# A change to a kernel

A Trainium2 kernel in Tile. Each change is traced through the code before it is run; then its result is given, and at the end why.

## The inputs

From the reference program:

~~~python
D_MODEL = 1024
BATCH = 1
SEQ = 1024
DEPTH = 1
GRID_W = 64
CTX_LEN = 256
N_DIR = 2
DN_HEADS = 4
DN_HEAD_DIM = 128
DN_WIDTH = DN_HEADS * DN_HEAD_DIM
DN_CHUNK = 64
SHORT_CONV = 3
S5_WIDTH = 512
S5_GROUP = 16
S5_GROUPS = S5_WIDTH // S5_GROUP
S5_STATE = 64
D_FF = 2816
FFN_CONV = 3
N_BRANCH = 2
N_MOD = 6
RMS_EPS = 1e-6
L2_EPS = 1e-6
IN_SIZES = (DN_WIDTH, DN_WIDTH, DN_WIDTH, DN_WIDTH, N_DIR * DN_HEADS, N_DIR * DN_HEADS, S5_WIDTH, D_MODEL, D_MODEL)
IN_COLS = 4 * DN_WIDTH + 2 * N_DIR * DN_HEADS + S5_WIDTH + N_BRANCH * D_MODEL
kernel_name = "hybrid_gdn_s5_convffn_block"
~~~

The reference program's inputs, by name, type and shape:

~~~text
x: float32 [1, 1024, 1024]
c: float32 [1, 1024]
ctx: float32 [1, 256, 1024]
c_ctx: float32 [1024]
w_ada: float32 [1, 1024, 6144]
b_ada: float32 [1, 6144]
norm1_w: float32 [1, 1024]
w_in: float32 [1, 1024, 4624]
dn_conv_w: float32 [1, 3, 1536]
dn_a_log: float32 [1, 2, 4]
dn_dt_bias: float32 [1, 2, 4]
dn_norm_w: float32 [1, 128]
w_a_out: float32 [1, 512, 1024]
s5_a_re: float32 [1, 2, 32, 64]
s5_a_im: float32 [1, 2, 32, 64]
s5_log_step: float32 [1, 2, 32]
s5_b_re: float32 [1, 2, 32, 64, 16]
s5_b_im: float32 [1, 2, 32, 64, 16]
s5_c_re: float32 [1, 2, 32, 16, 64]
s5_c_im: float32 [1, 2, 32, 16, 64]
s5_d: float32 [1, 512]
w_glu: float32 [1, 512, 1024]
b_glu: float32 [1, 1024]
w_b_out: float32 [1, 512, 1024]
w_o: float32 [1, 1024, 1024]
norm2_w: float32 [1, 1024]
w_up: float32 [1, 1024, 5632]
ffn_conv_w: float32 [1, 3, 3, 5632]
w_down: float32 [1, 2816, 1024]
norm_f_w: float32 [1024]
~~~

## The kernel

This version passes the check below. Parts that the changes do not touch are left out, as marked.

~~~python
from contextlib import ExitStack, nullcontext
from itertools import chain
import concourse.bass as bass
import concourse.tile as tile
from concourse import mybir
F32 = mybir.dt.float32
F32R = mybir.dt.float32r
F16 = mybir.dt.float16
BF16 = mybir.dt.bfloat16
AF = mybir.ActivationFunctionType
OP = mybir.AluOpType
PSUM = bass.MemoryType.PSUM
DRAM = bass.MemoryType.DRAM
D = 1024
T = 1024
TC = 256
TA = T + TC
KT = D // 128
NH = 4
NCH = TA // 128
NCX = TC // 128
FF = 2816
NFT = 2 * FF // 128
C_Q, C_K, C_V, C_Z, C_BA, C_U, C_G7, C_G8 = 0, 512, 1024, 1536, 2048, 2064, 2576, 3600
EPS = 1e-6
LATE_GATES = 4
TWO_PI_PARTS = (6.28125, 0.0019350051879882812, 3.019916050561733e-07)
def r32(ap):
    return ap.bitcast(F32)
class Banks:
    def __init__(self, pool, bufs):
        self.pool, self.bufs = pool, bufs
    def tile(self, shape, dt, tag, name):
        return self.pool.tile(shape, dt, tag=tag, name=name, bufs=self.bufs[tag])
class Zones:
    def __init__(self, where):
        self.where, self.pools = where, {}
    def tile(self, shape, dt, name, tag=None, bufs=1):
        return self.pools[self.where[tag or name]].tile(shape, dt, tag=tag or name, name=name, bufs=bufs)
DELTA_ZONES = {n: z for z, names in {
# ... lines 41 to 45 left out
class Kernel:
    def __init__(self, tc, ins, out, stack):
        self.tc, self.nc, self.ins, self.out, self.es = tc, tc.nc, ins, out, stack
        self.dbg = {}
        self.flip = 0
    def pool(self, name, bufs=1, **kw):
        return self.es.enter_context(self.tc.tile_pool(name=name, bufs=bufs, **kw))
    def tap(self, name, ap):
        if name in self.dbg:
            self.nc.sync.dma_start(self.dbg[name], ap)
    def copy(self, out, in_):
        self.flip ^= 1
        if self.flip:
            self.nc.scalar.copy(out, in_)
        else:
            self.nc.vector.tensor_copy(out, in_)
    def transpose(self, out, in_):
        k = in_.shape[0]
        self.nc.tensor.transpose(out, in_, self.ident[:k, :k])
    def rsqrt(self, pool, out, in_, mul, add, name):
        n = in_.shape[1]
        t = pool.tile([128, n], F32, name=name)
        self.nc.gpsimd.tensor_scalar(out=t, in0=in_, scalar1=mul, scalar2=add, op0=OP.mult, op1=OP.add)
        self.nc.gpsimd.tensor_tensor(out=out, in0=t, in1=self.mhalf[:, :n], op=OP.pow)
    def consts(self):
        nc = self.nc
        c = self.cpool = self.pool("const")
        cm = c.tile([128, 3, 128], F32, name="cm")
        nc.sync.dma_start(cm, self.ins["consts"][:, 0:3, :])
        self.ident, self.m_le, self.m_ge = (cm[:, i, :] for i in range(3))
        self.mhalf = c.tile([128, 64], F32, name="mhalf")
        nc.gpsimd.memset(self.mhalf, -0.5)
        self.ones = c.tile([128, 128], F32, name="ones")
        nc.vector.memset(self.ones, 1.0)
    def rows_to_cols(self, pool, ps, parts, name):
        nc = self.nc
        n = sum(p.shape[0] for p in parts)
        rows = pool.tile([128, 128], F32, name="rows")
        at = 0
# ... lines 85 to 87 left out
        tp = ps.tile([128, 512], F32, tag="tp", name="rc_ps")
        self.transpose(tp[:, :n], rows[:n, :])
        cols = self.cpool.tile([128, n], F32, name=name)
        nc.vector.tensor_copy(cols, tp[:, :n])
        return cols
    def startup(self, p, s5):
# ... lines 94 to 100 left out
        th = p.tile([128, 16], F32, name="th")
        nc.scalar.activation(th, colA[:, 0:16], AF.Tanh, scale=0.5)
        nc.vector.tensor_scalar(out=th, in0=th, scalar1=0.5, scalar2=0.5, op0=OP.mult, op1=OP.add)
        self.sT = self.cpool.tile([128, KT, 2], F32, name="sT")
        for r in range(2):
            nc.vector.tensor_mul(self.sT[:, :, r], th[:, r * 8:r * 8 + 8], colA[:, r * 8:r * 8 + 8])
        mods = [ps.tile([128, 512], F32, tag=("big" if i < 2 else "dl"), name="mods") for i in range(4)]
        xnT = p.tile([128, KT, TA], F32, name="xnT")
        ss = p.tile([128, NCH], F32, name="ss")
        rs = p.tile([128, NCH], F32, name="rs")
        next(s5)
        with self.tc.tile_pool(name="p0t", bufs=1, reuse_waits="tile") as tmp:
            todo = [(h, k) for h in range(2) for k in range(KT)]
            for i in range(NCH):
                src = ins["x"][0, i * 128:(i + 1) * 128, :] if i < 8 else ins["ctx"][0, (i - 8) * 128:(i - 7) * 128, :]
                xt = tmp.tile([128, D], F32, name="xt", bufs=4)
                nc.sync.dma_start(xt, src)
                sq = tmp.tile([128, D], BF16, name="sq")
# ... lines 119 to 121 left out
                for g in range(2):
                    tp = ps.tile([128, 4, 128], F32, tag="tp", name="xtp")
# ... lines 124 to 128 left out
                for h, k in todo[(8 * i) // 5:(8 * i + 8) // 5]:
                    wa = tmp.tile([128, D], F32, name="wa", bufs=5)
# ... lines 131 to 134 left out
        mcp = ps.tile([128, 16, 2], F32, tag="tp", name="mcp")
        for b in range(4):
            mrow = p.tile([2, 512], F32, name="mrow")
# ... lines 138 to 140 left out
        modc = p.tile([128, 16, 2], F32, name="modc")
        nc.vector.tensor_add(modc, mcp, colA[:, 24:40, None].to_broadcast([128, 16, 2]))
        am = p.tile([128, 8, 2], F32, name="am")
# ... lines 144 to 147 left out
    def modulate(self, p, xnT, am, modc):
        nc = self.nc
        self.hl = [None, None]
        for i in (1, 0):
            hp = self.es_hl[i].enter_context(self.tc.tile_pool(name="hl%d" % i, bufs=1, side="right", reuse_waits="tile"))
            self.hl[i] = [hp.tile([128, KT, 512], F32R, name="hl%d_%s" % (i, e)) for e in ("hi", "lo")]
        self.hc = [self.hcq.tile([128, KT, TC], F32R, tag="hcq", name="hc_" + e, bufs=2) for e in ("hi", "lo")]
# ... lines 155 to 162 left out
    def late_cols(self, p):
        ins = self.ins
        b_ada = ins["b_ada"].rearrange("o (r p) -> (o r) p", p=128)
        self.colB = self.rows_to_cols(p, self.ps, [
            ins["dn_conv_w"].rearrange("o t (r p) -> (o t r) p", p=128),
            ins["dn_norm_w"],
            ins["norm2_w"].rearrange("o (r p) -> (o r) p", p=128),
            b_ada[16:40, :],
            ins["b_glu"].rearrange("o (r p) -> (o r) p", p=128)], "colB")
        self.dnw = self.colB[:, 36:37]
    def w_tile(self, src, kt, eng=None, own=None):
        nc = self.nc
        m = src.shape[1]
        raw = self.wp.tile([128, KT, 128], F32, name="w_raw", bufs=2)
        nc.sync.dma_start(raw[:, :kt, :m], src.rearrange("(k p) m -> p k m", p=128))
        p, tag, bufs = own or (self.wp, "w", 2)
        hi = p.tile([128, KT, 128], F32R, tag=tag + "_hi", name="w_hi", bufs=bufs)
        lo = p.tile([128, KT, 128], F32R, tag=tag + "_lo", name="w_lo", bufs=bufs)
        self.rounded = nc.scalar.copy(hi[:, :kt, :m], raw[:, :kt, :m]).ins
        self.lowered = (eng or nc.gpsimd).tensor_sub(lo[:, :kt, :m], raw[:, :kt, :m], r32(hi[:, :kt, :m])).ins
        return hi, lo
    def gemm3(self, out, w, h, kt, m=128, sl=slice(None)):
        nc = self.nc
        n = 0
        for k in range(kt):
            for a, b in ((0, 0), (0, 1), (1, 0)):
                nc.tensor.matmul(out, lhsT=w[a][:, k, :m], rhs=h[b][k][:, sl] if isinstance(h[b], list) else h[b][:, k, sl], start=(n == 0), stop=(n == 3 * kt - 1))
                n += 1
    def proj(self, col, m=128, ctx=True, parts=3):
        w = self.w_tile(self.ins["w_in"][0, :, col:col + m], KT)
        units = [(self.hl[0], 512), (self.hl[1], 512)]
        if ctx:
            units.append((self.hc, 256))
        for i, (h, n) in enumerate(units[:parts]):
            ps = self.ps.tile([128, 512], F32, tag="big", name="pj")
            self.gemm3(ps[:m, :n], w, h, KT, m)
            yield i, ps[:m, :n]
    def cmul(self, e, outr, outi, ar, ai, br, bi, t):
        e1, e2 = e
        e1.tensor_mul(t[0], ar, br)
        e2.tensor_mul(t[1], ai, bi)
        e1.tensor_mul(t[2], ar, bi)
        e2.tensor_mul(t[3], ai, br)
        e1.tensor_sub(outr, t[0], t[1])
        e2.tensor_add(outi, t[2], t[3])
    def s5_setup(self, sp, tmp):
        nc, ins, ps = self.nc, self.ins, self.ps
        v = nc.vector
        G = 32
        car = tmp.tile([32, 2, 2, 64], F32, name="car")
        nc.sync.dma_start(car[:, 0], ins["s5_a_re"].rearrange("o r g n -> g (o r) n"))
        nc.sync.dma_start(car[:, 1], ins["s5_a_im"].rearrange("o r g n -> g (o r) n"))
        st = tmp.tile([128, G], F32, name="st")
        for r in range(2):
            nc.sync.dma_start(st[r * 64:(r + 1) * 64, :], ins["s5_log_step"][0, r:r + 1, :].to_broadcast([64, G]))
        ap = ps.tile([128, 512], F32, tag="dl", name="a_ps")
        for i in range(2):
            self.transpose(ap[:, i * G:(i + 1) * G], car[:, i].rearrange("g r n -> g (r n)"))
        a = tmp.tile([128, 2, G], F32, name="a")
        v.tensor_copy(a, ap[:, :2 * G].rearrange("p (i g) -> p i g", g=G))
        def t(name, *shape):
            return tmp.tile([128] + list(shape or (G,)), F32, name="s5" + name)
        def exp(x):
            k, r, q = t("ek"), t("er"), t("eq")
            b = tmp.tile([128, G], mybir.dt.int32, name="s5eb")
            v.tensor_scalar(out=x, in0=x, scalar1=-88.0, scalar2=88.0, op0=OP.max, op1=OP.min)
            v.tensor_scalar(out=k, in0=x, scalar1=1.4426950408889634, scalar2=12582912.0, op0=OP.mult, op1=OP.add)
            v.tensor_scalar_add(k, k, -12582912.0)
            v.scalar_tensor_tensor(out=r, in0=k, scalar=-0.693359375, in1=x, op0=OP.mult, op1=OP.add)
            v.scalar_tensor_tensor(out=r, in0=k, scalar=2.12194440e-4, in1=r, op0=OP.mult, op1=OP.add)
            horner(q, r, [1 / 40320.0, 1 / 5040.0, 1 / 720.0, 1 / 120.0, 1 / 24.0, 1 / 6.0, 0.5, 1.0])
            v.tensor_scalar(out=b, in0=k, scalar1=8388608.0, scalar2=1065353216.0, op0=OP.mult, op1=OP.add)
            v.scalar_tensor_tensor(out=x, in0=q, scalar=1.0, in1=b.bitcast(F32), op0=OP.add, op1=OP.mult)
        def horner(out, x, coef):
            v.tensor_scalar_mul(out, x, coef[0])
            for k in coef[1:]:
                v.scalar_tensor_tensor(out=out, in0=out, scalar=k, in1=x, op0=OP.add, op1=OP.mult)
# ... lines 240 to 244 left out
        def reduce(x):
            k = t("red")
            v.tensor_scalar(out=k, in0=x, scalar1=0.15915494309189535, scalar2=12582912.0, op0=OP.mult, op1=OP.add)
            v.tensor_scalar_add(k, k, -12582912.0)
            for c in TWO_PI_PARTS:
                v.scalar_tensor_tensor(out=x, in0=k, scalar=-c, in1=x, op0=OP.mult, op1=OP.add)
# ... lines 251 to 298 left out
        self.s5_rho = sp.tile([128, G], F32, name="s5_rho")
# ... lines 300 to 303 left out
        def ts(*shape):
            n = 1
            for d in shape:
                n *= d
            names = "abc"[:len(shape)]
            pat = "p (" + " ".join(names) + ") -> p " + " ".join(names)
            return [x[:, :n].rearrange(pat, **dict(zip(names, shape))) for x in scr]
        vv = (v, v)
        def bc(x, n):
            return x[:, :, None].to_broadcast([128, G, n])
# ... lines 314 to 318 left out
        cld = tmp.tile([128, 2, 4, 2, 64], F32, name="cld")
        bld = tmp.tile([32, 2, 2, 1024], F32, name="bld")
# ... lines 321 to 325 left out
        self.s5_d = sp.tile([16, G], F32, name="s5_d")
        nc.sync.dma_start(self.s5_d, ins["s5_d"].rearrange("o (g q) -> q (o g)", q=16))
        self.s5_msk = sp.tile([128, 192], F32, name="s5_msk")
        nc.sync.dma_start(self.s5_msk, ins["s5_reset"])
        bb = tmp.tile([128, 2, G, 16], F32, name="bb")
        for i in range(2):
            bp = ps.tile([128, 16, G], F32, tag="dl", name="b_ps")
# ... lines 333 to 335 left out
        self.s5_c = sp.tile([128, 2, G, 16], F32, name="s5_c")
        for i in range(2):
            cp = ps.tile([128, 4, 128], F32, tag="dl", name="c_ps")
# ... lines 339 to 343 left out
        self.s5_bb = sp.tile([128, 2, G, 16], F32, name="s5_bb")
# ... lines 345 to 358 left out
        self.s5_w = sp.tile([128, 2, G, 28], F32, name="s5_w")
# ... lines 360 to 364 left out
        self.s5_ph = sp.tile([128, 2, G, 8], F32, name="s5_ph")
        pg = tmp.tile([128, 2, G, 8], F32, name="pg")
# ... lines 367 to 371 left out
        self.s5_pg = sp.tile([128, 2, G, 8], F32, name="s5_pg")
        self.cmul(vv, self.s5_pg[:, 0], self.s5_pg[:, 1], pg[:, 0], pg[:, 1], bc(wr[:, 0], 8), bc(wi[:, 0], 8), ts(G, 8))
    def s5_half(self, p, hb, uc, ux, ysb):
# ... lines 375 to 378 left out
        t4 = [p.tile([128, 768], F32, name="s5t%d" % i) for i in range(4)]
        def outer(outr, outi, xr, xi, yr, yi, n, m, eng):
            t = [x[:, :4 * n * m].rearrange("p (g i q) -> p g i q", g=4, i=n) for x in t4]
            a, b = [x[:, :, :, None].to_broadcast([128, 4, n, m]) for x in (xr, xi)]
            c, d = [x[:, :, None, :].to_broadcast([128, 4, n, m]) for x in (yr, yi)]
            self.cmul(eng, outr, outi, a, b, c, d, t)
        vg = (v, g_)
        ph, pg, cc, bb, w = self.s5_ph, self.s5_pg, self.s5_c, self.s5_bb, self.s5_w
        hh = p.tile([128, 2, 4, 8, 16], F32, name="s5h")
        gg = p.tile([128, 2, 4, 8, 16], F32, tag="s5r", name="s5g", bufs=2)
        for out, x, y, first, second in ((hh, ph, cc, v.tensor_add, v.tensor_sub),
                                         (gg, pg, bb, v.tensor_sub, v.tensor_add)):
            t = [p.tile([128, 4, 8, 16], F32, name="s5o%d" % i) for i in range(2)]
# ... lines 392 to 399 left out
        tt = p.tile([128, 2, 768], F32, name="s5tt")
# ... lines 401 to 403 left out
        rho = p.tile([128, 4, 192], F32, name="s5rho")
        g_.tensor_tensor(rho, self.s5_msk[:, None, :].to_broadcast([128, 4, 192]),
                         self.s5_rho[:, gs, None].to_broadcast([128, 4, 192]), op=OP.mult)
        gt = p.tile([128, 2, 4, 128], F32, name="s5gt")
        for i in range(2):
            tp = ps.tile([128, 4, 128], F32, tag="tp", name="g_ps")
# ... lines 410 to 412 left out
        u = p.tile([128, 4, 192], F32, name="s5u")
        for k in range(2):
            tp = ps.tile([128, 512], F32, tag="tp", name="u_ps")
# ... lines 416 to 422 left out
        e_sb = p.tile([16, 4, 240], F32, tag="s5r", name="s5e", bufs=2)
        dd = p.tile([16, 4, 16], F32, name="s5dd")
        g_.tensor_tensor(dd, self.s5_d[:, gs, None].to_broadcast([16, 4, 16]),
                         self.ident[0:16, None, 0:16].to_broadcast([16, 4, 16]), op=OP.mult)
        ef = ps.tile([128, 512], F32, tag="dl", name="ef_ps")
        eb = ps.tile([128, 512], F32, tag="dl", name="eb_ps")
        for k in range(4):
            g = g0 + k
            for i in range(2):
                for rows, out, lo in ((slice(0, 64), ef, 0), (slice(64, 128), eb, 1)):
                    nc.tensor.matmul(out[0:16, k * 112:(k + 1) * 112], lhsT=bb[rows, i, g, :],
                                     rhs=hh[rows, i, k, lo:lo + 7, :].rearrange("p i q -> p (i q)"),
# ... lines 435 to 443 left out
        tm = p.tile([128, 4, 128], F32, name="s5tm")
# ... lines 445 to 448 left out
        for k in range(2):
            ks = slice(2 * k, 2 * k + 2)
            sp_ = []
            for i in range(2):
                s = ps.tile([128, 512], F32, tag="dl", name="s_ps")
# ... lines 454 to 464 left out
        zo = p.tile([128, 2, 770], F32, name="s5zo")
# ... lines 466 to 473 left out
        x = p.tile([128, 2, 4, 128], F32, tag="s5r", name="s5x", bufs=2)
# ... lines 475 to 483 left out
        yp = ps.tile([128, 4, 128], F32, tag="dl", name="y_ps")
# ... lines 485 to 492 left out
    def u_proj(self, p, u_d):
        for ct in range(4):
            for i, pj in self.proj(C_U + ct * 128):
                n = pj.shape[1]
                t = p.tile([128, 512], F32, tag="gth", name="ust", bufs=2)
                self.copy(t[:, :n], pj)
                self.nc.sync.dma_start(u_d[ct][:, i * 512:i * 512 + n], t[:, :n])
            yield
    def s5(self, p, u_d, y_d, up):
        nc, ps = self.nc, self.ps
        for ct in range(4):
            ut = p.tile([128, TA], F32, name="s5ut")
            nc.sync.dma_start(ut, u_d[ct])
            uc = p.tile([128, 8, 8, 16], F32, name="s5uc")
            ux = p.tile([32, 8, 8, 16], F32, name="s5ux")
            for k in range(2):
                for src, dst, n in ((ut[:, 0:T], uc, 128), (ut[:, T:TA], ux, 32)):
                    tp = ps.tile([128, 4, 128], F32, tag="tp", name="u1_ps")
# ... lines 511 to 514 left out
            ysb = p.tile([128, 8, 8, 16], F32, name="s5y")
            for h in range(2):
                self.s5_half(p, 2 * ct + h, uc, ux, ysb)
            yt = p.tile([128, 128, 8], F32, name="s5yt")
            for k in range(2):
                tp = ps.tile([128, 4, 128], F32, tag="tp", name="y1_ps")
# ... lines 521 to 526 left out
    def gates(self, p, g7_d, g8_d):
        nc = self.nc
        for col, dst in ((C_G8, g8_d), (C_G7, g7_d)):
            for ct in range(8):
                late = col == C_G7 and ct >= 8 - LATE_GATES
                for i, pj in self.proj(col + ct * 128, ctx=False, parts=1 if late else 2):
                    th = p.tile([128, 512], F32, tag="gth", name="gth", bufs=2)
                    nc.scalar.activation(th, pj, AF.Tanh, scale=0.5)
                    nc.sync.dma_start(dst[ct][:, i * 512:(i + 1) * 512], th)
    def late_gates(self, d, g7_d, banks, tags):
        nc = self.nc
        for ct in range(8 - LATE_GATES, 8):
            c0 = C_G7 + ct * 128
            w = self.w_tile(self.ins["w_in"][0, :, c0:c0 + 128], KT, nc.vector)
            pg = self.ps.tile([128, 512], F32, tag=banks[ct % 2], name="pg")
            self.gemm3(pg, w, self.hl[1], KT)
            th = d.tile([128, 512], F32, tag=tags[ct % 2], name="gth")
            nc.scalar.activation(th, pg, AF.Tanh, scale=0.5)
            nc.sync.dma_start(g7_d[ct][:, 512:], th)
    def z_proj(self, d, z_d, i, banks, tags):
        nc = self.nc
        for ct in range(4):
            c0 = C_Z + ct * 128
            w = self.w_tile(self.ins["w_in"][0, :, c0:c0 + 128], KT, (None, nc.vector)[i])
            pz = self.ps.tile([128, 512], F32, tag=banks[ct % 2], name="pz")
            self.gemm3(pz, w, self.hl[i], KT)
            th = d.tile([128, 512], F32, tag=tags[ct % len(tags)], name="zth")
            nc.scalar.activation(th, pz, AF.Tanh, scale=0.5)
            nc.vector.scalar_tensor_tensor(out=th, in0=th, scalar=1.0, in1=pz, op0=OP.add, op1=OP.mult)
            nc.sync.dma_start(z_d[ct][:, i * 512:(i + 1) * 512], th)
            yield
    def decay_setup(self, tmp):
# ... lines 559 to 561 left out
        bat = tmp.tile([16, TA], F32, name="bat")
        for i, pj in self.proj(C_BA, 16):
            self.copy(bat[:, i * 512:i * 512 + pj.shape[1]], pj)
        bp = ps.tile([128, NCH, 16], F32, tag="tp", name="ba_ps")
# ... lines 566 to 568 left out
        self.beta = p.tile([128, NCH, 8], F32, name="beta")
# ... lines 570 to 573 left out
        prm = tmp.tile([128, 2, 8], F32, name="dprm")
# ... lines 575 to 577 left out
        x = tmp.tile([128, NCH, 8], F32, name="dx")
        v.tensor_add(x, bp[:, :, 8:16], prm[:, 1, None, :].to_broadcast([128, NCH, 8]))
        e, s, y = (tmp.tile([128, NCH, 8], F32, name="d" + n) for n in "esy")
# ... lines 581 to 591 left out
        g = tmp.tile([128, NCH, 8], F32, name="dg")
        v.scalar_tensor_tensor(out=g, in0=x, scalar=-1.0, in1=prm[:, 0, None, :].to_broadcast([128, NCH, 8]),
                               op0=OP.mult, op1=OP.mult)
        self.g_hl = [p.tile([128, NCH, 8], F32R, name="dg_hi"), p.tile([128, NCH, 8], F32R, name="dg_lo")]
        v.tensor_copy(self.g_hl[0], g)
        v.tensor_sub(self.g_hl[1], g, r32(self.g_hl[0]))
        self.mr = [p.tile([128, 128], F32R, name="mgt_r"), p.tile([128, 128], F32R, name="mlt_r")]
        ms = tmp.tile([128, 2, 128], F32, name="dmask")
# ... lines 600 to 602 left out
        dp = ps.tile([128, 3, NCH, 8], F32, tag="tp", name="dec_ps")
        for r in range(2):
            hs = slice(4 * r, 4 * r + 4)
            for k, m in enumerate(((self.m_le, ms[:, 0], self.ones), (self.m_ge, ms[:, 1], self.ones))[r]):
                nc.tensor.matmul(dp[:, k, :, hs], lhsT=m, rhs=g[:, :, hs], start=True, stop=True)
        self.dec = p.tile([128, 3, NCH, 8], F32, name="dec")
        nc.scalar.activation(self.dec, dp, AF.Exp)
        self.egn = p.tile([128, NCH, 8], F32, name="egn")
        v.tensor_scalar_mul(self.egn, self.dec[:, 0], -1.0)
    def qkv(self, cv, side, z, early):
# ... lines 613 to 616 left out
        for c in (5, 6, 4, 7, 0, 1, 3, 8, 2, 9):
            for d, n in ((self.kT, "kT"), (self.ktok, "ktok"), (self.vtok, "vtok")):
                d[c] = self.kv.tile([128, NH, 128], F32, name="%s%d" % (n, c))
        self.qT = [None, None]
        W = TA + 4
        raws = [cv.tile([128, W], F32, name="cvraw%d" % i) for i in range(2)]
# ... lines 623 to 626 left out
        def segs(what):
            return ((0, TC), (TC + 2, W - 2))[what == "q":]
        def project(n, what, h):
# ... lines 630 to 632 left out
            for i, pj in self.proj(col, ctx=what != "q"):
                at = TC + 3 + i * 512 if i < 2 else 1
                nc.scalar.copy(raw[:, at:at + pj.shape[1]], pj)
            c = cv.tile([128, W - 2], F32, name="cvc", bufs=2)
            o0 = segs(what)[0][0]
# ... lines 638 to 648 left out
        def groups(what):
            return ((0, 2), (2, 6), (6, 10))[what == "q":]
        def tokens(what, h, c):
            out = []
            for c0, c1 in groups(what):
                m = c1 - c0
                tp = ps.tile([128, 4, 128], F32, tag="tp", name="kq_ps")
# ... lines 656 to 662 left out
                ss = cv.tile([128, 4], F32, name="kss", bufs=2)
                sq = cv.tile([128, 128], F32, name="ksq")
                for k in range(m):
                    nc.scalar.activation(sq, tp[:, k, :], AF.Square, accum_out=ss[:, k:k + 1])
                rs = cv.tile([128, 4], F32, name="krs", bufs=2)
# ... lines 668 to 677 left out
        def back(what, h, dsts):
            if what == "q" and h % 2 == 0:
                self.qT[h // 2] = self.hcq.tile([128, 2, NCH - NCX, 128], F32, tag="hcq", name="qT%d" % (h // 2), bufs=2)
            for (c0, c1), dst in zip(groups(what), dsts):
                tq = ps.tile([128, 4, 128], F32, tag="tp", name="kqT_ps")
                for k in range(c1 - c0):
                    self.transpose(tq[:, k, :], dst[k])
                if what == "q":
                    self.copy(self.qT[h // 2][:, h % 2, c0 - NCX:c1 - NCX, :], tq[:, :c1 - c0])
                    continue
                for k in range(c1 - c0):
                    self.copy(self.kT[c0 + k][:, h, :], tq[:, k])
# ... lines 690 to 706 left out
    def delta_setup(self, p):
        nc, ins = self.nc, self.ins
        lv = p.tile([128, 2, 5, 128], F16, name="lvl")
        nc.sync.dma_start(lv[:, 0], ins["lvl_f"][:, 0:5, :])
        nc.sync.dma_start(lv[:, 1], ins["lvl_b"][:, 0:5, :])
        self.lvl = lv
        self.blocks = {}
        self.ident16 = p.tile([128, 128], F16, name="ident16")
        nc.vector.tensor_copy(self.ident16, self.ident)
        self.nident16 = p.tile([128, 128], F16, name="nident16")
        nc.vector.tensor_scalar_mul(self.nident16, self.ident, -1.0)
    def block(self, p, name):
        if name not in self.blocks:
            self.blocks[name] = p.tile([128, 2 * NH, 128], F16, name=name)
            self.nc.vector.memset(self.blocks[name], 0.0)
        return self.blocks[name]
    def turn(self, p, n, shape, dt, name, own, spare):
        if n < own + 2:
            k = n % own
        else:
            k = (own, *range((own + 2) % own, own), *range((own + 2) % own))[(n - own - 2) % (own + 1)]
        if k < own:
            return p.tile(shape, dt, name="%s_%d" % (name, k), tag="%s_%d" % (name, k))
        return self.kv.tile(shape, dt, name="%s_%d" % (name, k), tag=spare)
    def delta_u(self, n, cs, tile, tag):
        nc, ps = self.nc, self.ps
        v, g_ = nc.vector, nc.gpsimd
        def b3(x):
            return x[:, :, None].to_broadcast([128, NH, 128])
        def bank():
            return ps.tile([128, NH, 128], F32, tag=tag, name="dps")
        u = tile([128, 2 * NH, 128], F32, "u32", n)
        ats = []
        for r in range(2):
            c = cs[r]
            hs = slice(4 * r, 4 * r + 4)
            sp = bank()
            for i in range(2):
                gm = tile([128, NH, 128], F32R, "gm%d" % i, n)
# ... lines 746 to 753 left out
            for out, cmp in ((es, OP.is_gt), (ei, OP.is_ge)):
                if cmp == OP.is_gt or c >= NCX:
                    g_.affine_select(out=out, in_=ei, pattern=[[0, NH], [sg, 128]], base=0, channel_multiplier=-sg,
                                     compare_op=cmp, fill=0.0)
            kp = bank()
            for h in range(NH):
                nc.tensor.matmul(kp[:, h, :], lhsT=self.kT[c][:, h, :], rhs=self.kT[c][:, h, :], start=True, stop=True)
# ... lines 761 to 766 left out
    def delta_pre(self, p, n, cs, given=None):
        nc, ps = self.nc, self.ps
        v, g_ = nc.vector, nc.gpsimd
        X = 2 * NH
        f3 = "p h i -> p (h i)"
        def m3(x, k=NH):
            return x[:, None, :].to_broadcast([128, k, 128])
        par = "ab"[n % 2]
        def bank(tag="pt"):
            return ps.tile([128, 512], F32, tag=tag, name="dps")
        lvb = bank("l" + par).rearrange("p (j x i) -> p j x i", j=2, x=X)
        def grp(t):
            return t.rearrange("p (h i) -> p h i", h=NH)
        def own(shape, dt, name, n):
            if name[:2] == "ei":
                return self.turn(p, n, shape, dt, name, 3, ("ktok1", "vtok1")[int(name[2])])
            return p.tile(shape, dt, name=name, bufs=2 if name == "es" else 1)
# ... lines 784 to 788 left out
        G = [slice(32 * g, 32 * g + 32) for g in range(4)]
        Rf, Qf = self.block(p, "Rf%d" % (n % 2)), self.block(p, "Qf%d" % (n % 2))
        def masked(l):
            us = p.tile([128, X, 128], F16, name="us" + par)
            for r in range(2):
                v.tensor_mul(us[:, 4 * r:4 * r + 4], uh[:, 4 * r:4 * r + 4], m3(self.lvl[:, r, l, :]))
            return us
        def cm(name):
            return p.tile([128, X, 32], F16, name=name + par, bufs=2)
        R, Q = cm("Rc"), cm("Qc")
# ... lines 799 to 802 left out
        for l in range(1, 5):
            us = masked(l)
            pp = lvb[:, 0]
            for x in range(X):
                nc.tensor.matmul(pp[:, x, :], lhsT=us[:, x, :], rhs=Q[:, x, :], start=True, stop=True)
            pe = self.block(p, "Pe%d" % (2 * (n % 2) + l % 2))
            for g in G:
                nc.scalar.copy(pe[g, :, g], pp[g])
            rp = lvb[:, 1]
            for x in range(X):
                nc.tensor.matmul(rp[:, x, :], lhsT=pe[:, x, :], rhs=R[:, x, :], start=True, stop=True)
            Rn, Q = cm("Rc"), cm("Qc")
            v.tensor_add(Rn, rp, R)
            R = Rn
# ... lines 817 to 821 left out
        def pairs(r):
            return ((0, 1), (2, 3)) if r == 0 else ((1, 0), (3, 2))
        p5 = bank()[:, :128].rearrange("p (h i) -> p h i", h=NH)
        for h in range(NH):
            for r in range(2):
                for a, b in pairs(r):
                    nc.tensor.matmul(p5[G[b], h, :], lhsT=uh[G[a], 4 * r + h, G[b]], rhs=Q[G[a], 4 * r + h, :],
                                     start=True, stop=True)
        P5 = p.tile([128, NH, 32], F16, name="P5" + par)
        nc.scalar.mul(P5, p5, -1.0)
        r5 = bank()[:, :128].rearrange("p (h i) -> p h i", h=NH)
        q5 = bank()[:, :128].rearrange("p (h i) -> p h i", h=NH)
        for h in range(NH):
            for r in range(2):
                for a, b in pairs(r):
                    nc.tensor.matmul(q5[G[b], h, :], lhsT=R[G[b], 4 * r + h, :], rhs=P5[G[b], h, :], start=True, stop=True)
        for h in range(NH):
            for r in range(2):
                for a, b in pairs(r):
                    nc.tensor.matmul(r5[G[a], h, :], lhsT=P5[G[b], h, :], rhs=R[G[b], 4 * r + h, :], start=True, stop=True)
        for r in range(2):
            hs = slice(4 * r, 4 * r + 4)
            for a, b in pairs(r):
                nc.scalar.copy(Qf[G[b], hs, G[a]], q5[G[b]])
                v.tensor_copy(Rf[G[a], hs, G[b]], r5[G[a]])
        H = (slice(0, 64), slice(64, 128))
        p6 = bank()[:, :256].rearrange("p (h i) -> p h i", h=NH)
        for h in range(NH):
            for r in range(2):
                A, B = H[r], H[1 - r]
                nc.tensor.matmul(p6[B, h, :], lhsT=uh[A, 4 * r + h, B], rhs=Qf[A, 4 * r + h, A], start=True, stop=True)
        P6 = p.tile([128, NH, 64], F16, name="P6" + par)
        nc.scalar.mul(P6, p6, -1.0)
        r6 = bank()[:, :256].rearrange("p (h i) -> p h i", h=NH)
        q6 = bank()[:, :256].rearrange("p (h i) -> p h i", h=NH)
        for h in range(NH):
            for r in range(2):
                A, B = H[r], H[1 - r]
                nc.tensor.matmul(q6[B, h, :], lhsT=Rf[B, 4 * r + h, B], rhs=P6[B, h, :], start=True, stop=True)
        for h in range(NH):
            for r in range(2):
                A, B = H[r], H[1 - r]
                nc.tensor.matmul(r6[A, h, :], lhsT=P6[B, h, :], rhs=Rf[B, 4 * r + h, B], start=True, stop=True)
        for r in range(2):
            A, B = H[r], H[1 - r]
            hs = slice(4 * r, 4 * r + 4)
            nc.scalar.copy(Qf[B, hs, A], q6[B])
            v.tensor_copy(Rf[A, hs, B], r6[A])
        yield
        out = []
        eh = p.tile([128, X, 128], F16, name="eh")
        el = p.tile([128, X, 128], F16, name="el")
        dl = p.tile([128, X, 128], F16, name="dl")
        for r in range(2):
            hs = slice(4 * r, 4 * r + 4)
            f1 = grp(bank())
            f1f = f1.rearrange(f3)
            def mm(o, l, x, start=False, stop=False):
                nc.tensor.matmul(o, lhsT=l, rhs=x, start=start, stop=stop, skip_group_check=True)
# ... lines 881 to 887 left out
            v.scalar_tensor_tensor(out=el[:, hs], in0=f1, scalar=-1.0, in1=eh[:, hs], op0=OP.mult, op1=OP.subtract)
            d = grp(bank())
            for h in range(NH):
                x = 4 * r + h
# ... lines 892 to 898 left out
            R2 = p.tile([128, NH, 128], F32, name="R2_%d" % r, bufs=2)
# ... lines 900 to 902 left out
    def delta_step(self, p, c, r, R2, last):
        nc, ps = self.nc, self.ps
        v = nc.vector
        hs = slice(4 * r, 4 * r + 4)
        kd = p.tile([128, NH, 128], F32, name="kd%d" % r)
        nc.gpsimd.tensor_tensor(kd, self.ktok[c], self.dec[:, 1, c, hs, None].to_broadcast([128, NH, 128]), op=OP.mult)
        S = self.S[r]
        y = p.tile([128, NH, 128], F32, name="y%d" % r, bufs=2)
        if S is not None and not last:
            Sd = p.tile([128, NH, 128], F32, name="Sd%d" % r)
# ... lines 913 to 915 left out
        else:
            kp = ps.tile([128, NH, 128], F32, tag="s%d" % r, name="ks_ps")
# ... lines 918 to 923 left out
        tp = ps.tile([128, NH, 128], F32, tag="s%d" % r, name="ty_ps")
# ... lines 925 to 928 left out
        if not last:
            dp = ps.tile([128, NH, 128], F32, tag="s%d" % r, name="ds_ps")
            for h in range(NH):
                nc.tensor.matmul(dp[:, h, :], lhsT=kd[:, h, :], rhs=vn[:, h, :], start=True, stop=True)
            Sn = p.tile([128, NH, 128], F32, name="S%d" % r, bufs=2)
# ... lines 934 to 939 left out
    def delta_out(self, p, c, r, at, S, vn, first, tag):
# ... lines 941 to 943 left out
        def bank():
            return ps.tile([128, NH, 128], F32, tag=tag, name="o_ps")
        oq = bank()
        for h in range(NH):
            nc.tensor.matmul(oq[:, h, :], lhsT=self.qT[h // 2][:, h % 2, c - NCX, :], rhs=S[:, h, :], start=True, stop=True)
        if tag == "so" and r == 0:
            ob = p.tile([128, NH, 128], F32, name="ob")
        else:
            ob = self.kv.tile([128, NH, 128], F32, name="ob", tag={"p1": "kT1", "la": "ktok0", "so": "kT0"}[tag])
        for h in range(NH):
            nc.scalar.mul(ob[:, h], oq[:, h], self.dec[:, 0, c, 4 * r + h:4 * r + h + 1])
        qp = bank()
        for h in range(NH):
            nc.tensor.matmul(qp[:, h, :], lhsT=self.kT[c][:, h, :], rhs=self.qT[h // 2][:, h % 2, c - NCX, :],
                             start=True, stop=True)
        v.tensor_mul(at, qp, at)
        op = bank()
        for h in range(NH):
            nc.tensor.matmul(op[:, h, :], lhsT=at[:, h, :], rhs=vn[:, h, :], start=True, stop=True)
        if first:
            v.tensor_add(o, op, ob)
# ... lines 965 to 967 left out
    def delta_post(self, p, c, z_d, sz, bank):
        nc, ps = self.nc, self.ps
        o = self.o[:, c]
        ss = p.tile([128, NH], F32, name="oss")
        sq = p.tile([128, 128], F32, name="osq")
        for h in range(NH):
            nc.scalar.activation(sq, o[:, h], AF.Square, accum_out=ss[:, h:h + 1])
        rs = p.tile([128, NH], F32, name="ors")
        self.rsqrt(p, rs, ss, 4.0 / 128, 4.0 * EPS, "ort")
        nc.gpsimd.tensor_tensor(o, o, rs[:, :, None].to_broadcast([128, NH, 128]), op=OP.mult)
        tp = bank("on_ps")
        for h in range(NH):
            self.transpose(tp[:, h, :], o[:, h, :])
# ... lines 981 to 984 left out
    def delta_order(self):
        return list(range(NCH)), list(range(NCX))[::-1] + list(range(NCX, NCH))[::-1]
    def delta(self, p, z_d, begun):
# ... lines 988 to 991 left out
        for n in range(NCH):
# ... lines 993 to 1002 left out
            for c in posts if n < NCH - 2 else ():
                def bank(name):
                    return self.ps.tile([128, NH, 128], F32, tag="so", name=name)
                sz = p.tile([128, NH, 128], F32, name="sz")
                self.delta_post(p, c, z_d, sz, bank)
            if n < NCH - 2:
                posts = []
            seen.update(cs)
        return posts
    def ada_late(self, p, dst):
        nc, ps, ins = self.nc, self.ps, self.ins
        self.modc = dst.tile([128, 24], F32, name="modc")
        self.mod5 = dst.tile([128, D], F32, name="mod5")
        for m in range(4):
            for i in range(2):
                sl = slice(i * 512, (i + 1) * 512)
                acc = p.tile([128, 512], F32, name="ada_acc")
                for k in range(KT):
                    wa = p.tile([128, 512], F32, name="ada_w", bufs=3)
# ... lines 1022 to 1031 left out
                mp = ps.tile([128, 512], F32, tag="dl", name="ada_ps")
# ... lines 1033 to 1038 left out
                else:
                    br = p.tile([1, 512], F32, tag="ada_b", name="ada_b")
# ... lines 1041 to 1045 left out
        self.mod2h = dst.tile([128, 8], F32, name="mod2h")
        nc.vector.tensor_scalar_mul(self.mod2h, self.modc[:, 0:8], 0.5)
        self.a2 = dst.tile([128, 8], F32, name="a2")
        nc.vector.scalar_tensor_tensor(out=self.a2, in0=self.modc[:, 16:24], scalar=1.0, in1=self.colB[:, 37:45],
                                       op0=OP.add, op1=OP.mult)
        self.bglu = dst.tile([128, 8], F32, name="bglu")
        nc.vector.tensor_scalar_mul(self.bglu, self.colB[:, 69:77], 0.5)
    def split(self, pair, sl, x, eng=None):
        self.nc.scalar.copy(pair[0][sl], x)
        (eng or self.nc.gpsimd).tensor_sub(pair[1][sl], x, r32(pair[0][sl]))
    def late_posts(self, p, z_d, cs):
        def bank(name):
            return self.ps.tile([128, NH, 128], F32, tag="dn", name=name, bufs=2)
        sz = [p.tile([128, NH, 128], F32, name="sz%d" % c) for c in cs]
        for t, c in zip(sz, cs):
            self.delta_post(p, c, z_d, t, bank)
            self.ya_split(c)
            yield
    def glu(self, gp, tmp, y_d, side, done):
        nc, ps, ins = self.nc, self.ps, self.ins
        y = [[tmp.tile([128, T], F32R, name="y%d_%s" % (ct, e)) for ct in range(4)] for e in ("hi", "lo")]
# ... lines 1067 to 1071 left out
        self.gl = [gp.tile([128, 4, T], F32R, name="gl_hi"), gp.tile([128, 4, T], F32R, name="gl_lo")]
        for ct in range(4):
# ... lines 1074 to 1082 left out
            for w in (w1, w2):
                pp.append(ps.tile([128, T], F32, tag="up", name="gl12", bufs=3))
# ... lines 1085 to 1087 left out
            for i in range(2):
                sl = slice(i * 512, (i + 1) * 512)
                z1 = tmp.tile([128, 512], F32, name="z1")
                t2 = tmp.tile([128, 512], F32, name="t2")
# ... lines 1092 to 1095 left out
    def ya_tiles(self, p):
        self.ya = [[p.tile([128, NH, 512], F32R, tag="ya%d%s" % (i, e), name="ya%d_%s" % (i, e)) for e in ("hi", "lo")]
                   for i in range(2)]
    def ya_split(self, c):
        at = c % 4 * 128
        self.split(self.ya[c // 4], (slice(None), slice(None), slice(at, at + 128)), self.o[:, c], self.nc.vector)
    def merge(self, mp, tmp, g7_d, g8_d):
        nc, ps, ins = self.nc, self.ps, self.ins
        self.mix = [[mp[i].tile([128, KT, 512], F32R, name="mix%d_%s" % (i, e)) for e in ("hi", "lo")] for i in range(2)]
        for ct in range(KT):
# ... lines 1106 to 1109 left out
            for d in (g7_d, g8_d):
                ts.append([tmp.tile([128, 512], F32, tag="t%d" % len(ts), name="t78", bufs=2) for i in range(2)])
                for i in range(2):
                    nc.sync.dma_start(ts[-1][i], d[ct][:, i * 512:(i + 1) * 512])
            for w, h in ((wa, None), (wb, self.gl)):
                pp.append(ps.tile([128, T], F32, tag="up", name="pab", bufs=3))
# ... lines 1116 to 1127 left out
    def out_proj(self, tmp, i, side):
        nc, ps, ins = self.nc, self.ps, self.ins
        def add(ct, ot):
            tp = ps.tile([128, 4, 128], F32, tag="dn", name="ot_ps", bufs=2)
            for j in range(4):
                self.transpose(tp[:, j, :], ot[:, j * 128:(j + 1) * 128])
            x2 = self.x2[:, 4 * i:4 * i + 4, ct * 128:(ct + 1) * 128]
            nc.vector.tensor_add(x2, tp, x2)
        for ct in range(KT):
# ... lines 1137 to 1140 left out
            pw = ps.tile([128, 512], F32, tag="up", name="pw", bufs=3)
            self.gemm3(pw, w, self.mix[i], KT)
            ot = tmp.tile([128, 512], F32, tag="t0", name="ot", bufs=2)
# ... lines 1144 to 1148 left out
    def norm2(self, hp, tmp, g):
        nc, ps = self.nc, self.ps
        h2 = [hp.tile([128, KT, 512], F32R, name="h2%d_%s" % (g, e)) for e in ("hi", "lo")]
        self.h2.append(h2)
        xs = []
        for i in range(4):
            x2 = self.x2[:, 4 * g + i]
            ss = tmp.tile([128, 1], F32, name="n2ss", bufs=2)
            if i % 2 == 0:
                pair = tmp.tile([128, 2, D], F32, tag="ya%d%s" % (i // 2, "hi"), name="xn")
            xn = pair[:, i % 2]
            nc.scalar.activation(xn, x2, AF.Square, accum_out=ss)
            rs = tmp.tile([128, 1], F32, name="n2rs", bufs=2)
# ... lines 1162 to 1165 left out
        for k in range(KT):
            tp = ps.tile([128, 512], F32, tag="dn", name="xn_ps", bufs=2)
            for i in range(4):
                self.transpose(tp[:, i * 128:(i + 1) * 128], xs[i][:, k * 128:(k + 1) * 128])
            h = tmp.tile([128, 512], F32, tag="ya%dlo" % (k % 2), name="h2f")
# ... lines 1171 to 1174 left out
    def up_weights(self, ct, own=None):
        return self.w_tile(self.ins["w_up"][0, :, ct * 128:(ct + 1) * 128], KT, own=own)
    def up_start(self, w):
        u = self.ps.tile([128, T], F32, tag="up", name="up_ps", bufs=3)
        self.gemm3(u[:, 0:512], w, self.h2[0], KT)
        return u
    def ffn(self, fp, begun):
# ... lines 1182 to 1184 left out
        GD = 2
# ... lines 1186 to 1189 left out
        def conv(ct, halves=1):
# ... lines 1191 to 1196 left out
            acc = fp.tile([128, T], F32, tag="cacc", name="cacc", bufs=3)
# ... lines 1198 to 1216 left out
        def products(out, group, i, h, first, last):
            n, e = 0, 3 * len(group) - 1
            for g, w in group:
                for a, b in ((0, 0), (0, 1), (1, 0)):
                    nc.tensor.matmul(out, lhsT=g[a][:, i * 128:(i + 1) * 128], rhs=w[b][:, h * 512:(h + 1) * 512],
                                     start=(first and n == 0), stop=(last and n == e))
                    n += 1
        def down(group):
            for i in range(8):
                for h in range(2):
                    dn = ps.tile([128, 512], F32, tag="dn", name="dn_ps", bufs=2)
                    products(dn, group, i, h, True, True)
                    x2 = self.x2[:, i, h * 512:(h + 1) * 512]
                    v.tensor_add(x2, dn, x2)
        def down_last(old, new, is_):
            banks = []
            for i in is_:
                if i % 4 < 3:
                    u = ps.tile([128, T], F32, tag="up", name="dn2_ps", bufs=3)
                    banks.append([u[:, 0:512], u[:, 512:1024]])
                else:
                    banks.append([ps.tile([128, 512], F32, tag="dn", name="dn_ps", bufs=2) for _ in range(2)])
# ... lines 1239 to 1247 left out
        def down_weights(j):
            with self.tc.issue_after(self.lowered):
                raw = fp.tile([128, D], F32, tag="wd_raw", name="wd_raw", bufs=2)
                nc.sync.dma_start(raw, ins["w_down"][0, j * 128:(j + 1) * 128, :])
                nc.gpsimd.tensor_mul(raw, raw, self.mod5)
                wd = [fp.tile([128, D], F32R, tag="wd_hi", name="wd_hi", bufs=3),
                  fp.tile([128, D], F32R, tag="wd_lo", name="wd_lo", bufs=3)]
                self.split(wd, slice(None), raw)
            return wd
        gs, wds = [], []
        for j in range(nj):
# ... lines 1259 to 1263 left out
            if end:
                wds.append(down_weights(j))
                self.nf, self.sq = [fp.tile([128, D], F32, tag="wd_raw", name=n, bufs=2) for n in ("nf", "fsq")]
                nc.sync.dma_start(self.nf, ins["norm_f_w"][None, :].to_broadcast([128, D]))
            gp = [fp.tile([128, T], F32R, name="g_hi", bufs=3), fp.tile([128, T], F32R, name="g_lo", bufs=3)]
# ... lines 1269 to 1278 left out
    def final(self, tmp, i):
        nc = self.nc
        x2 = self.x2[:, i]
        y = tmp.tile([128, D], F32, tag="cacc", name="fy", bufs=3)
        ss = tmp.tile([128, 1], F32, name="fss", bufs=2)
        nc.scalar.activation(self.sq, x2, AF.Square, accum_out=ss)
        rs = tmp.tile([128, 1], F32, name="frs", bufs=2)
        self.rsqrt(tmp, rs, ss, 1.0 / D, EPS, "frt")
        nc.vector.scalar_tensor_tensor(out=y, in0=x2, scalar=rs, in1=self.nf, op0=OP.mult, op1=OP.mult)
        nc.sync.dma_start(self.out[0, i * 128:(i + 1) * 128, :], y)
    def ffn_cols(self, tmp, dst):
# ... lines 1290 to 1292 left out
        self.colC = dst.tile([128, n], F32, name="colC")
        for a in range(0, n, 128):
            m = min(128, n - a)
            rt = tmp.tile([128, 128], F32, tag="ada_b", name="crow")
            nc.sync.dma_start(rt[:m], rows[a:a + m, :])
            tp = ps.tile([128, 512], F32, tag="tp", name="crow_ps")
# ... lines 1299 to 1301 left out
    def run(self):
        tc = self.tc
        def P(**kw):
            return tc.tile_pool(bufs=1, reuse_waits="tile", **kw)
        self.consts()
        dp = self.pool("scratch", space=DRAM)
        y_d = dp.tile([4, 128, T], F32, name="y_d")
        z_d = dp.tile([4, 128, T], F32, name="z_d")
        u_d = dp.tile([4, 128, TA], F32, name="u_d")
        g7_d = dp.tile([8, 128, T], F32, name="g7_d")
        g8_d = dp.tile([8, 128, T], F32, name="g8_d")
        rs = self.es.enter_context(ExitStack())
        self.hcq = rs.enter_context(P(name="hcq", side="right"))
        with ExitStack() as p1:
# ... lines 1316 to 1340 left out
            with P(name="cv") as cv:
                with P(name="ada") as tmp:
                    side = chain(self.ada_late(tmp, late), self.ffn_cols(tmp, late))
                    def early(shape, dt, name, n):
                        if name == "u32":
                            return cv.tile(shape, dt, name=name, tag="cvraw%d" % n)
                        return tmp.tile(shape, dt, name=name, tag="ada_w", bufs=3)
# ... lines 1348 to 1369 left out
        self.o = op.tile([128, NCH - NCX, NH, 128], F32, name="o")
# ... lines 1371 to 1376 left out
        with ExitStack() as m1, ExitStack() as m0:
# ... lines 1378 to 1388 left out
            self.x2 = xp.tile([128, 8, D], F32, name="x2")
# ... lines 1390 to 1422 left out
_INS = ["x", "c", "ctx", "c_ctx", "w_ada", "b_ada", "norm1_w", "w_in", "dn_conv_w", "dn_a_log", "dn_dt_bias",
# ... lines 1424 to 1426 left out
def build(tc, ins, out):
    with ExitStack() as es:
        Kernel(tc, ins, out, es).run()
def kernel(**inputs):
# ... lines 1431 to 1437 left out
    for n, a in given.items():
        arrays["in_" + n] = a
        ins[n] = nc.dram_tensor("in_" + n, a.shape, mybir.dt.from_np(a.dtype), kind="ExternalInput").ap()
    out = nc.dram_tensor("out_0", (1, T, D), F32, kind="ExternalOutput").ap()
# ... lines 1442 to 1446 left out
~~~

## The check

Each version is built for the chip and then run in the instruction-level simulator with its race detector on. The run must end, and the outputs must be finite and agree with the reference within bounds. A version can fail by a data race, a semaphore race, a deadlock, NaN or inf, wrong values, a read of memory that it has not written, or a refusal by the build. The simulator fills memory that was never written with NaN and refuses most reads of bytes that still belong to an earlier tile. Tile gives a tile its slot at its first write; tiles of one tag take their slots in the order in which the code first writes them, while other ready work may be reordered; a deadlock over slots is found when the kernel is built.

## Change 1, to the kernel above

~~~diff
--- before.py
+++ after.py
@@ -774,7 +774,10 @@
         par = "ab"[n % 2]
         def bank(tag="pt"):
             return ps.tile([128, 512], F32, tag=tag, name="dps")
-        lvb = bank("l" + par).rearrange("p (j x i) -> p j x i", j=2, x=X)
+        lb = bank("l" + par)
+        lvb = lb.rearrange("p (j x i) -> p j x i", j=2, x=X)
+        def part(at, n):
+            return lb[:, at:at + n * NH].rearrange("p (h i) -> p h i", h=NH)
         def grp(t):
             return t.rearrange("p (h i) -> p h i", h=NH)
         def own(shape, dt, name, n):
@@ -821,7 +824,7 @@
         yield
         def pairs(r):
             return ((0, 1), (2, 3)) if r == 0 else ((1, 0), (3, 2))
-        p5 = bank()[:, :128].rearrange("p (h i) -> p h i", h=NH)
+        p5 = part(0, 32)
         for h in range(NH):
             for r in range(2):
                 for a, b in pairs(r):
@@ -829,8 +832,8 @@
                                      start=True, stop=True)
         P5 = p.tile([128, NH, 32], F16, name="P5" + par)
         nc.scalar.mul(P5, p5, -1.0)
-        r5 = bank()[:, :128].rearrange("p (h i) -> p h i", h=NH)
-        q5 = bank()[:, :128].rearrange("p (h i) -> p h i", h=NH)
+        r5 = part(128, 32)
+        q5 = part(256, 32)
         for h in range(NH):
             for r in range(2):
                 for a, b in pairs(r):
@@ -845,15 +848,15 @@
                 nc.scalar.copy(Qf[G[b], hs, G[a]], q5[G[b]])
                 v.tensor_copy(Rf[G[a], hs, G[b]], r5[G[a]])
         H = (slice(0, 64), slice(64, 128))
-        p6 = bank()[:, :256].rearrange("p (h i) -> p h i", h=NH)
+        p6 = part(0, 64)
         for h in range(NH):
             for r in range(2):
                 A, B = H[r], H[1 - r]
                 nc.tensor.matmul(p6[B, h, :], lhsT=uh[A, 4 * r + h, B], rhs=Qf[A, 4 * r + h, A], start=True, stop=True)
         P6 = p.tile([128, NH, 64], F16, name="P6" + par)
         nc.scalar.mul(P6, p6, -1.0)
-        r6 = bank()[:, :256].rearrange("p (h i) -> p h i", h=NH)
-        q6 = bank()[:, :256].rearrange("p (h i) -> p h i", h=NH)
+        r6 = part(256, 64)
+        q6 = part(0, 64)
         for h in range(NH):
             for r in range(2):
                 A, B = H[r], H[1 - r]
~~~

### Trace

1. The diff, all inside `delta_pre`:
- Hunk 1: the PSUM tile of tag `"l" + par` ("la" or "lb", [128, 512] F32, one 2 KiB bank) is named `lb`. `lvb` stays the same view. The new `part(at, n)` returns columns at..at+4n of `lb` as [128, 4, n].
- Hunk 2: `p5` moves from a fresh "pt" tile to `lb` columns 0:128.
- Hunk 3: `r5` moves to `lb` columns 128:256 and `q5` to 256:384. Before, each had its own "pt" tile.
- Hunk 4: `p6` moves to columns 0:256, `r6` to 256:512 and `q6` to 0:256. Six "pt" allocations per call go away.

2. Bounds and shapes. With NH = 4, `part(0,32)` ends at 128, `part(128,32)` at 256, `part(256,32)` at 384, `part(0,64)` at 256 and `part(256,64)` at 512. All lie inside 512 columns, and the shapes equal the old ones. Operands stay F32 in PSUM, written by TensorE and read by ScalarE and VectorE, which is legal. The parameter `n` of `part` is local and leaves the `n` of `delta_pre` alone.

3. Reuse of columns. `lvb[:, 0]` is columns 0:256 (`pp`) and `lvb[:, 1]` is 256:512 (`rp`). Can `p5` overwrite data still needed? `pp` is last read by `nc.scalar.copy(pe[g, :, g], pp[g])` and `rp` by `v.tensor_add(Rn, rp, R)`; lines 817 to 821 are left out. These are write-after-read pairs between engines on one tile, and Tile tracks them. `q6` overlaps `p6`, but `nc.scalar.mul(P6, p6, -1.0)` is traced before, and the `q6` matmuls take `rhs=P6[B, h, :]`, so `p6` is consumed first. `r6` covers the old `q5`, which is read by `nc.scalar.copy(Qf[G[b], hs, G[a]], q5[G[b]])`; `p6` reads `Qf`, and the write-after-read edge holds as well. No value is lost.

4. Who writes each view before it is read. `pairs(0)` = (0,1),(2,3) and `pairs(1)` = (1,0),(3,2). So b runs 1, 3, 0, 2 and a runs 0, 2, 1, 3. For each h, `p5[G[b]]` and `q5[G[b]]` fill all four quadrants, and `r5[G[a]]` does too. `p6[B]`, `q6[B]` and `r6[A]` cover both halves over r = 0, 1. Every read finds fresh data.

5. Written-bits. Every moved matmul has `start=True, stop=True`. The Trainium skill, "PSUM — Partial Sum Buffer", states that such a matmul clears bits over its bank and quadrants, leaves data alone and overwrites its own elements. Nothing accumulates here, so `q5` keeps its values when the `r5` matmuls clear its bits.

6. Readers on two engines. `nc.scalar.copy(... q5[G[b]])` and `v.tensor_copy(... r5[G[a]])` now read one bank. For r=0, ScalarE reads quadrants 1 and 3 and VectorE reads 0 and 2; for r=1 the roles swap. ScalarE on quadrant 0 could therefore meet VectorE on quadrant 0. Tile's bank tracker serializes same-bank pairs of two engines within one tensor, and both views are of the one tensor `lb`. The same covers `q6[B]` against `r6[A]`. This suspicion closes on the tracker.

7. TensorE against TensorE. Two TensorE instructions get queue order only. The same skill page warns that two writes from different row tiles of one tiling mode into one bank and quadrant collide, and that software must synchronize them. The row tile follows the start partition of `lhsT` and `rhs`; the output quadrant follows the output's start partition. Each group moved in hunks 2 and 3, as (row start, output quadrant):
- `p5`: operands on `G[a]`, output on `G[b]`: (0→1), (64→3), (32→0), (96→2), the same for h = 0..3. Each quadrant is written from one row tile only.
- `q5`: `lhsT=R[G[b], ...]`, `rhs=P5[G[b], h, :]`, output `G[b]`: (32→1), (96→3), (0→0), (64→2).
- `r5`: `lhsT=P5[G[b], h, :]`, `rhs=R[G[b], ...]`, output `G[a]`: (32→0), (96→2), (0→1), (64→3).
In the passing version each group has its own tile, so a quadrant of a bank sees a single row tile while both `q5` and `r5` are live.

8. `p5` to `q5`. Quadrant 1 is written from row 0 by `p5` and from row 32 by `q5`. Is there a wait between? Yes: `nc.scalar.mul(P5, p5, -1.0)` reads all of `p5` after its matmuls complete, and every `q5` matmul reads `P5`. The chain runs through semaphores, so this pair is ordered.

9. `q5` to `r5`. Both loops read only `R` and `P5`, and no instruction of another engine is traced between them. The last trip of `q5` (h=3) writes (32→1), (96→3), (0→0), (64→2) into columns 352:384. The first trip of `r5` (h=0) writes (32→0), (96→2), (0→1), (64→3) into columns 128:160. Quadrant 0 of `lb` is thus written from row tile 0 and, two instructions later, from row tile 32. Quadrant 2 is written from row 64 by the last `q5` matmul and from row 96 by the second `r5` matmul. All use 32×32 tiles. Does anything order them? The columns are disjoint and `r5` needs nothing from `q5`; `P5` was already waited for by the first `q5` matmul. The columns of `r5` were last read in the level loop, so any wait for those readers does not imply completion of `q5`. The Trainium skill, "TensorE: Matmul & The Clock Gate", states that matmuls in distinct row groups run concurrently, starting a few nanoseconds apart, though they start and end in program order. Program order does not prevent overlap. Each writes 32 fp32 columns, above the four columns at which the collision error was measured. This is a bank conflict.

10. `q6` to `r6`. `q6[B]` takes operands on B: r=0 gives (64→64:128), r=1 gives (0→0:64). `r6[A]` takes operands on B: r=0 gives (64→0:64), r=1 gives (0→64:128). The last `q6` matmul (h=3, r=1) writes partitions 0:64 from row 0, and the very next one, `r6` (h=0, r=0), writes partitions 0:64 of the same bank from row 64. A write-after-read wait for the `q5` copies was met long before. This is a second conflict of the same kind. `p6` to `q6` is ordered through `P6`.

11. Slots. `lb` now lives until the `r6` copy instead of the end of the level loop. `delta_out` can be called with tag "la", and its caller in `delta` is left out, so a slot cycle cannot be traced. The removed "pt" tiles took their slot waits along; the later `grp(bank())` tiles remain and demand on "pt" only falls.

12. Weighing. Bounds, coverage, bits and cross-engine access all close. The `q5`/`r5` pair of step 9 is met in the first call of `delta_pre`, and the `q6`/`r6` pair of step 10 follows; both have only queue order between different row tiles in one bank. A slot deadlock on "la" is merely possible and rests on unprinted lines. The forecast is a PSUM bank conflict reported as a data race.

Verdict before the run: it fails with a data race (chance of passing: 17 in 100).

### Result

The version failed with a data race.

~~~text
PsumBankConflict: PSUM bank conflict (core 0): PE WRITE(dps_5840) and the earlier PE WRITE(dps_5840) both use PSUM bank 0, partitions 0-31, and nothing orders them: the earlier instruction is PE instruction #3302 and engine PE is only synchronized with PE instructions through #3269. PSUM collision: two Tensor Engine matmuls from different row tiles (stationary operands at SBUF partitions 0 and 32, tiling mode 32x32) write the same PSUM bank quadrant (partitions 0-31 and 0-31) without ordering. The PE array runs different row tiles of one tiling mode concurrently; on trn2 this is NRT error 1004 (PSUM_COLLISION) at 4 or more fp32 columns per matmul and silently wrong sums at 1-2 columns.
Prior Instruction I-6011 :  PE Matmult out=[dt.float32@dps_5840_set+352:[[512, 32], [1, 32]]] in=[dt.float16@P5a_5995_set+96:[[128, 32], [1, 32]], dt.float16@Rca_5967_set+224:[[256, 32], [1, 32]]] start_tensor_calc=True stop_tensor_calc=True tile_size=(32, 32) tile_position=(0, 0) ldweights=False 
Current Instruction I-6013 :  PE Matmult out=[dt.float32@dps_5840_set+128:[[512, 32], [1, 32]]] in=[dt.float16@Rca_5967_set+8192:[[256, 32], [1, 32]], dt.float16@P5a_5995_set+4096:[[128, 32], [1, 32]]] start_tensor_calc=True stop_tensor_calc=True tile_size=(32, 32) tile_position=(32, 0) ldweights=False 
~~~

## Trying a fix

Steps 9 and 10 found this. I-6011 is the last `q5` matmul on quadrant 0, at +352 from row tile 0; I-6013 is `r5`, at +128 from row tile 32; both are in `dps_5840`, bank 0, partitions 0-31. The `r5` and `r6` lines need another bank than `q5` and `q6`.

~~~diff
--- before.py
+++ after.py
@@ -833,5 +833,5 @@
         P5 = p.tile([128, NH, 32], F16, name="P5" + par)
         nc.scalar.mul(P5, p5, -1.0)
-        r5 = part(128, 32)
+        r5 = bank()[:, :128].rearrange("p (h i) -> p h i", h=NH)
         q5 = part(256, 32)
         for h in range(NH):
@@ -856,5 +856,5 @@
         P6 = p.tile([128, NH, 64], F16, name="P6" + par)
         nc.scalar.mul(P6, p6, -1.0)
-        r6 = part(256, 64)
+        r6 = bank()[:, :256].rearrange("p (h i) -> p h i", h=NH)
         q6 = part(0, 64)
         for h in range(NH):
~~~

With `r5` and `r6` in tiles of tag "pt", each quadrant of either bank has one row tile per group. In `lb`, `q5` follows `p5` through `P5`, `q6` follows `p6` through `P6`, and `p6` waits for ScalarE's reads of `q5` in its bank. That last wait rests on bank tracking, since the columns are disjoint. Two "pt" tiles return out of six removed; the failing version already built with the long-lived `lb`, so a slot deadlock is unlikely. Chance of passing: 88 in 100.

The patched version passed the check.

The run confirms that the patched version has no unordered conflict left in the simulator; it was not run on a chip. The patch cures the fault: `r5` and `r6` get their own banks and no wait is added between the loops. It gives up two of the six moves into `lb`. No run tested the `r6` line alone. For the `p6` matmuls of r=1 the wait for ScalarE's reads of `q5` does not rest on bank tracking alone: they read the part of `Qf` which the last ScalarE copy of `q5` writes.

## Why change 1 failed

The rule is in the message and in the Trainium skill, "PSUM — Partial Sum Buffer", which agree: different row tiles of one tiling mode must not write one bank quadrant unordered. In the passing kernel the same matmul lines were safe because `r5` and `q5` had separate `bank()` tiles, as had `r6` and `q6`.

A run on the chip would fail too: these matmuls write 32 fp32 columns, and the same page gives error 1004 from 4 columns up.

The trace in hindsight. The forecast was right. Step 9 decided it, and it holds.

Steps 3 and 11 rested on left-out lines; step 11 said that its caller was left out. The first run settles the doubt of step 11: the build found no slot deadlock on "la". The patched version keeps `p5`, `q5`, `p6` and `q6` in `lb`, so step 8, and step 3 for those four views, hold in the simulator; `r6` over the old `q5` columns, also in step 3, is not shown by a run. The `q6`/`r6` conflict of step 10 and the shared-bank readers of step 6 are not shown either: the first run stopped earlier, and the patched version separates both pairs.

To carry over. When outputs of small matmuls (32 or 64 operand partitions) are packed into one PSUM tile, list the operand start partition and the output quadrant of each. Two different row tiles of one tiling mode on one quadrant of the bank need a wait for the completion of the earlier matmul between them, such as one through another engine that reads its output, or an explicit drain, or separate tiles; disjoint columns do not help.
